# A change to a kernel

A Trainium2 kernel in Tile. Each change is traced through the code before it is run; then its result is given, and at the end why.

## The inputs

From the reference program:

~~~python
D_MODEL = 1024
BATCH = 1
SEQ = 1024
DEPTH = 1
HEAD_DIM = 64
N_HEADS_DIL = 8
N_HEADS_FOX = 8
D_DIL = N_HEADS_DIL * HEAD_DIM
D_FOX = N_HEADS_FOX * HEAD_DIM
D_MIX = D_DIL + D_FOX
D_IN = 3 * D_DIL + 3 * D_FOX + N_HEADS_FOX
DILATED_BRANCHES = ((128, 1), (512, 4), (2048, 16))
SEG = 128
BLOCK_Q = 128
N_BUCKETS = 32
MAX_DISTANCE = 2048
N_GROUPS = 4
EXPERTS_PER_GROUP = 8
N_EXPERTS = N_GROUPS * EXPERTS_PER_GROUP
TOP_K_IN_GROUP = 2
D_EXPERT = 256
EPS = 1e-6
SCALE = HEAD_DIM ** -0.5
NEG_INF = -1e30
kernel_name = "hymba_dilated_fox_hmoe_layer"
_drawn_inputs = setup_inputs
def setup_inputs(seed: int = 0) -> dict:
    key = jax.random.key(seed)
    ks = jax.random.split(key, 20)
    f32 = jnp.float32
    nrm = lambda k, shape, s: jax.random.normal(k, shape, f32) * s
    return {
        "x": nrm(ks[0], (BATCH, SEQ, D_MODEL), 1.0),
        "w_in": nrm(ks[1], (DEPTH, D_MODEL, D_IN), D_MODEL ** -0.5),
        "b_forget": 2.0 + nrm(ks[2], (DEPTH, N_HEADS_FOX), 0.5),
        "attn_norm": 1.0 + nrm(ks[3], (DEPTH, D_MODEL), 0.02),
        "out_norm_dil": 1.0 + nrm(ks[4], (DEPTH, D_DIL), 0.02),
        "out_norm_fox": 1.0 + nrm(ks[5], (DEPTH, D_FOX), 0.02),
        "w_out": nrm(ks[6], (DEPTH, D_MIX, D_MODEL), D_MIX ** -0.5),
        "ffn_norm": 1.0 + nrm(ks[7], (DEPTH, D_MODEL), 0.02),
        "w_router_group": nrm(ks[8], (DEPTH, D_MODEL, N_GROUPS), D_MODEL ** -0.5),
        "b_router_group": nrm(ks[9], (DEPTH, N_GROUPS), 0.01),
        "w_router_expert": nrm(ks[10], (DEPTH, D_MODEL, N_EXPERTS), D_MODEL ** -0.5),
        "b_router_expert": nrm(ks[11], (DEPTH, N_EXPERTS), 0.01),
        "w_expert_gate": nrm(ks[12], (DEPTH, N_EXPERTS, D_MODEL, D_EXPERT), D_MODEL ** -0.5),
        "w_expert_up": nrm(ks[13], (DEPTH, N_EXPERTS, D_MODEL, D_EXPERT), D_MODEL ** -0.5),
        "w_expert_down": nrm(ks[14], (DEPTH, N_EXPERTS, D_EXPERT, D_MODEL), D_EXPERT ** -0.5),
        "rel_bias": nrm(ks[15], (N_BUCKETS, N_HEADS_DIL), 0.5),
        "final_norm": 1.0 + nrm(ks[16], (D_MODEL,), 0.02),
    }
def setup_inputs(seed=0):
    import zlib
    import numpy as np
    out = dict(_drawn_inputs(seed))
    spreads = {}
    factors = {'out_norm_dil': 3.134,
     'out_norm_fox': 3.173,
     'ffn_norm': 2.757,
     'b_router_group': 6.914,
     'b_router_expert': 4.002,
     'final_norm': 2.867}
    for name, (base, spread) in spreads.items():
        noise = np.random.default_rng([zlib.crc32(name.encode()), seed]).standard_normal(out[name].shape)
        drawn = base * np.exp(spread * noise) if base else spread * noise
        out[name] = __import__('jax').numpy.asarray(drawn.astype(out[name].dtype))
    for name, factor in factors.items():
        out[name] = (out[name] * factor).astype(out[name].dtype)
    return out
~~~

## The kernel

This version passes the check below. Parts that the changes do not touch are left out, as marked.

~~~python
import math
from contextlib import ExitStack
import numpy as np
import concourse.bass as bass
import concourse.tile as tile
from concourse import mybir
from concourse._compat import with_exitstack
from concourse.masks import make_identity
F32 = mybir.dt.float32
F32R = mybir.dt.float32r
BF = mybir.dt.bfloat16
I32 = mybir.dt.int32
AF = mybir.ActivationFunctionType
ALU = mybir.AluOpType
AX = mybir.AxisListType
PSUM = bass.MemoryType.PSUM
DRAM = bass.MemoryType.DRAM
P = 128
T = 1024
D = 1024
NT = T // P
KT = D // P
NE = 32
FE = 256
EPS = 1e-6
NEG = -1e30
BIG = 3e38
RW = 1152
RC = 288
NR = 8
FIX1 = 1
GA = 0
KS = 1
GQ = lambda nc: nc.gpsimd
KEEP = 66
DV = 0
HS, HQ = 1, 1
EC, PL = 2, ()
LH = 0
S1 = 1
AHD = ("r2 r3", "r4 r5", "s0 r6 r7", "r8 d6", "d0 d1", "d2 d3", "r9", "d4 d5")
LATE = ("r10",)
FIX2 = 1
XF = (0, 0, 1, 1, 0, 0, 1, 2)
FSE, FSO = 25, 25
BT = 8
ORD = ((0, 1, 2, 3), (1, 2, 3, 0))
F7 = 41
NK = 3
SP = 1
OL0 = (20, 21, 22, 23)
OL1 = (20, 21, 22, 23)
LAG, LAG0 = 2, 52
AHEAD = 4
ND = 7
EV = 0
OOB = 4 * T
@with_exitstack
def hymba_layer(ctx, tc, x, w_in, b_forget, attn_norm, out_norm_dil, out_norm_fox, w_out, ffn_norm,
# ... lines 60 to 64 left out
    dram = ctx.enter_context(tc.tile_pool(name="dram", bufs=1, space=DRAM))
    const = ctx.enter_context(tc.tile_pool(name="const", bufs=1))
    bigp = ctx.enter_context(tc.tile_pool(name="bigp", bufs=4))
    ps = ctx.enter_context(tc.tile_pool(name="ps", bufs=1, space=PSUM))
    def bank(tag, bufs):
        return ps.tile([P, 512], F32, tag=tag, name=tag, bufs=bufs)
    b_s = lambda: bank("s", 3)
    b_pt = lambda: bank("pt", 2)
    b_pv = lambda: bank("pv", 1)
    b_pj = lambda: bank("pj", 2)
    R_d = dram.tile([8, RW], F32, name="R_d")
    G_d = dram.tile([8, P, RW], F32, name="G_d")
    C_d = dram.tile([8, T], F32, name="C_d")
    O_d = dram.tile([T, D], F32, name="O_d")
    XD_d = dram.tile([T, D], F32, name="XD_d")
    X2_d = dram.tile([T, D + 4], F32, name="X2_d")
    Y_d = dram.tile([2 * T, D], F32, name="Y_d")
    def bc_rows(src, n):
        return bass.AP(tensor=src.tensor, offset=src.offset, ap=[[0, P], [1, n]])
    def split(hi, lo, src, eng=None):
        ins = nc.scalar.activation(hi, src, AF.Copy)
        (eng or nc.vector).tensor_tensor(lo, src, hi, op=ALU.subtract)
        return ins
    warm = const.tile([P, 1], F32, name="warm")
    nc.vector.memset(warm, 1.0)
    nc.scalar.activation(warm, warm, AF.Sqrt)
    ident = const.tile([P, P], F32, name="ident")
    make_identity(nc, ident)
    identb = const.tile([P, P], BF, name="identb")
    nc.vector.tensor_copy(identb, ident)
    maskb = const.tile([P, P], BF, name="maskb")
    tri = const.tile([P, P], F32, name="tri")
    ones = const.tile([P, P], F32, name="ones")
    onesb = const.tile([P, P], BF, name="onesb")
    stri = const.tile([P, P], BF, name="stri")
    jp = const.tile([P, P], F32, name="jp")
    nc.gpsimd.iota(jp, pattern=[[1, P]], base=0, channel_multiplier=-1, allow_small_or_imprecise_dtypes=True)
    nc.vector.tensor_scalar(maskb, jp, 0.0, NEG, op0=ALU.is_gt, op1=ALU.mult)
    nc.vector.tensor_scalar(tri, jp, 0.0, None, op0=ALU.is_ge)
# ... lines 104 to 106 left out
    zeros = const.tile([P, P], F32, name="zeros")
    nc.vector.memset(zeros, 0.0)
    ssg = const.tile([P, 2, 4, NT], F32, name="ssg")
    rso = const.tile([P, 2, NT], F32, name="rso")
    hT = [bigp.tile([P, 4, T], F32R, tag="big", name=f"hT{i}") for i in range(4)]
    hTh = lambda kt: hT[kt // 4][:, kt % 4, :]
    hTl = lambda kt: hT[2 + kt // 4][:, kt % 4, :]
    wp = ctx.enter_context(tc.tile_pool(name="wst", bufs=1))
    raw_d, want = {}, []
    queued = []
    def hold(d, ins):
        tc.add_manual_dep(d.ins, ins.name,
                          mybir.DependencyInfo(mybir.DependencyClass.Sync, mybir.DependencyReason.DATA),
                          reason="bounded DMA backlog")
    def wload(dst, src, behind=None):
        d = nc.sync.dma_start(dst, src)
        queued.append(d.ins)
        if len(queued) > AHEAD:
            hold(d, queued[-1 - AHEAD])
        if behind is not None:
            hold(d, behind)
    NRING = 9
    def expert(i):
        q, c = divmod(i, 4)
        return 2 * q + (0, 16, 17, 1)[c]
    half = lambda tag: wp.tile([P, 2, 4, FE], F32, tag=tag, name="ring", bufs=2)
    ring = []
    def load_r(n, behind=None):
        if n >= 2 * NE:
            return
        i, h = divmod(n, 2)
        e = expert(i)
        for i, w in enumerate((w_gate, w_up)):
            wload(ring[n % NRING][:, i], w[e][h * 512:(h + 1) * 512, :].rearrange("(k p) f -> p k f", p=P), behind)
    with ExitStack() as actx:
        ap = actx.enter_context(tc.tile_pool(name="attn", bufs=1))
        gain = wp.tile([P, D], F32, tag="q2", name="gain", bufs=2)
        xpair = []
        def load_x(t):
            if t % 2 == 0:
                xpair.append(wp.tile([P, 2, D], F32, tag="q1", name="xt", bufs=2))
            xt = xpair[-1][:, t % 2]
            nc.sync.dma_start(xt, x[t * P:(t + 1) * P, :])
            return xt
        def norm_in(t, xt):
            sq = ap.tile([P, D], F32, tag="on", name="sq", bufs=1)
            ss = ap.tile([P, 1], F32, tag="nm", name="ss", bufs=8)
            nc.scalar.activation(sq, xt, AF.Square, accum_out=ss)
            rs = ap.tile([P, 1], F32, tag="nm", name="rs", bufs=8)
# ... lines 156 to 158 left out
            h = ap.tile([P, D], F32, tag="prob", name="h", bufs=4)
            nc.vector.scalar_tensor_tensor(h, xt, rs, gain, op0=ALU.mult, op1=ALU.mult)
            for g in range(2):
                tp = b_pt()
                for j in range(4):
                    kt = 4 * g + j
                    nc.tensor.transpose(tp[:, j * P:(j + 1) * P], h[:, kt * P:(kt + 1) * P], ident)
                tk = slice(t * P, (t + 1) * P)
                split(hT[g][:, :, tk], hT[2 + g][:, :, tk], tp.rearrange("p (k c) -> p k c", c=P))
        def bias_table():
            rb = ap.tile([P, P], F32, tag="pth", name="rb", bufs=3)
# ... lines 170 to 172 left out
            at = ap.tile([4, P], F32, tag="pth", name="at", bufs=3)
            nc.gpsimd.iota(at, pattern=[[1, P]], base=0, channel_multiplier=-32, allow_small_or_imprecise_dtypes=True)
            rn = ap.tile([4, P], F32, tag="pth", name="rn", bufs=3)
            nc.vector.tensor_scalar(rn, at, 0.0, NEG, op0=ALU.is_ge, op1=ALU.mult)
            nc.vector.scalar_tensor_tensor(rn, at, 8.0, rn, op0=ALU.is_lt, op1=ALU.mult)
            oh = ap.tile([P, 3, RC], F32, tag="prob", name="oh", bufs=4)
            nc.sync.dma_start(oh, onehot[0:P])
            on = ap.tile([4, 3, RC], F32, tag="prob", name="on", bufs=4)
            nc.sync.dma_start(on, onehot[P:P + 4])
            L = wp.tile([P, 3, RC], F32, tag="q1", name="L", bufs=2)
            M = ap.tile([P, RC], F32, tag="on", name="M", bufs=1)
            for d in range(3):
                bk = b_s()
                nc.tensor.matmul(bk[:, :RC], rb, oh[:, d, :], start=True, stop=False)
                nc.tensor.matmul(bk[:, :RC], rn, on[:, d, :], start=False, stop=True)
# ... lines 188 to 198 left out
        def load_w(c0, cn, kts=KT, k0=0, spare=False, eng=None, extra=0):
            raw = wp.tile([P, kts, cn + extra], F32, tag="wraw", name="wraw", bufs=2)
            rows = w_in[k0 * P:(k0 + kts) * P].rearrange("(k p) c -> p k c", p=P)
            nc.sync.dma_start(raw[:, :, 0:cn], rows[:, :, c0:c0 + cn])
            if extra:
                nc.sync.dma_start(raw[:, :, cn:], rows[:, :, 3072:3080])
                cn += extra
            if spare:
                hi = ap.tile([P, kts, cn], F32R, tag="bias", name="whi", bufs=2)
                lo = ap.tile([P, kts, cn], F32R, tag="bias", name="wlo", bufs=2)
            else:
                hl = wp.tile([P, 2, kts, cn], F32R, tag="whl", name="whl", bufs=2)
# ... lines 211 to 213 left out
        lf = ap.tile([P, 8, NT], F32, name="lf")
        bfb = ap.tile([P, 8], F32, name="bfb")
        nc.sync.dma_start(bfb, bc_rows(b_forget, 8))
        def forget_sum():
            tmp = ap.tile([P, 8, NT], F32, name="ftmp")
# ... lines 219 to 225 left out
            lfa = ap.tile([P, 8, NT], F32, name="lfa")
# ... lines 227 to 232 left out
            nct = ap.tile([64, P], F32, tag="prob", name="nct", bufs=4)
            nc.vector.tensor_scalar(nct, bk[:64, :P], -1.0, None, op0=ALU.mult)
            nc.sync.dma_start(C_d.rearrange("h (t j) -> (h t) j", j=P), nct)
        def load_v(quad):
            c0 = (1024 if quad < 2 else 2560) + (quad % 2) * 256
            return [load_w(c0, 256, 4, k0, extra=0 if quad else 8) for k0 in (0, 4)]
# ... lines 239 to 253 left out
        def new_v():
            return ap.tile([P, NT, 4, P], F32R, tag="vq", name="vq")
        def q_cols(pair):
            fox, j = divmod(pair, 4)
            return fox * 1536 + j * P
        def proj_qk(pair, wq=None):
            qb = q_cols(pair)
            both = [wp.tile([P, 2, T], F32R, tag=n, name=n, bufs=2) for n in ("q1", "q2", "k2")]
# ... lines 262 to 285 left out
        def load_bias(pair, hd):
            fox, j = divmod(pair, 4)
            h = 2 * j + hd
            bias = ap.tile([P, T], F32, tag="bias", name="bias", bufs=2)
            if fox:
                nc.sync.dma_start(bias, bass.AP(tensor=C_d.tensor, offset=C_d.offset + h * T, ap=[[0, P], [1, T]]))
            else:
                nc.sync.dma_start(G_d[h], bass.AP(tensor=R_d.tensor, offset=R_d.offset + h * RW, ap=[[0, P], [1, RW]]))
                nc.sync.dma_start(bias, bass.AP(tensor=G_d.tensor, offset=G_d.offset + h * P * RW + 127,
                                                ap=[[RW - 1, P], [1, T]]))
            return bias
        def scores(pr, fox, qk, bias, den, hd, st):
            q1, q2, k2 = qk
            for qq in range(2):
# ... lines 300 to 302 left out
                pt_ = ap.tile([P, T], F32, tag="prob", name="prob", bufs=4)
                nm = None
                for c0, n in ([(0, 384), (384, 256)] if qi == 4 else [(c, min(512, nk - c)) for c in range(0, nk, 512)]):
# ... lines 306 to 313 left out
                    nm2 = ap.tile([P, 1], F32, tag="nm", name="nm", bufs=8)
# ... lines 315 to 324 left out
        def values(pr, vq, vh, oT, hd, st):
            def trans_q(jj, qq, tp):
                diag = jj == st
                for kk in range(2):
                    kb = 2 * jj + kk
                    if diag and kk == 1:
                        if qq == 0:
                            continue
                        o = 256
                    else:
                        o = kk * 256 + qq * P
                    nc.tensor.transpose(tp[:, o:o + P], pr[qq][:, kb * P:(kb + 1) * P], ident)
            def trans(jj, tp=None):
                diag = jj == st
                if tp is None:
                    tp = b_pt()
                    trans_q(jj, 0, tp)
                trans_q(jj, 1, tp)
                n = 384 if diag else 512
                pth = ap.tile([P, 512], F32R, tag="pth", name="pth", bufs=3)
                ptl = ap.tile([P, 512], F32R, tag="ptl", name="ptl", bufs=3)
                split(pth[:, :n], ptl[:, :n], tp[:, :n])
                return pth, ptl
# ... lines 348 to 371 left out
            ol = ap.tile([64, 256], F32, tag="ol", name="ol", bufs=2)
            nc.scalar.activation(ol, pv[64:128, :256], AF.Copy)
            nc.vector.tensor_tensor(oT[hd * 64:hd * 64 + 64, st * 256:(st + 1) * 256], pv[0:64, :256], ol, op=ALU.add)
        def finish_pair(pair, oT, den):
            rden = ap.tile([P, NT, 2], F32, tag="rden", name="rden", bufs=2)
            nc.vector.reciprocal(rden, den)
            on = ap.tile([P, NT, 2, 64], F32, tag="on", name="on", bufs=1)
# ... lines 379 to 390 left out
            for t in range(NT):
                sc = ap.tile([P, P], F32, tag="sc", name="sc", bufs=2)
# ... lines 393 to 403 left out
        def load_wo(half):
            for k in range(4):
                if half == 0 and k < 2:
                    if k == 0:
                        raws = wp.tile([P, 2, D], F32, tag="whl", name="woraw2", bufs=2)
                    raw = raws[:, k]
                else:
                    raw = wp.tile([P, D], F32, tag="wraw", name="woraw", bufs=2)
# ... lines 412 to 416 left out
        def out_dil():
            load_wo(0)
            nxt = None
            xts_ = [wp.tile([P, 2, D], F32, tag=tag, name="xtd", bufs=2) for tag in ("q2", "k2")]
            ohl = wp.tile([P, 2, 2, 512], F32R, tag="q1", name="odhl", bufs=2)
            for t in range(NT + 1):
                cur = nxt
                if t < NT:
                    rows = slice(t * P, (t + 1) * P)
                    ot = wp.tile([P, 512], F32, tag="wraw", name="otd", bufs=2)
# ... lines 427 to 469 left out
        for i, _ in enumerate(g0):
# ... lines 471 to 473 left out
        gT = const.tile([P, KT], F32, name="gT")
        nc.sync.dma_start(gT, ffn_norm.rearrange("o (k p) -> p (o k)", p=P))
        gO = const.tile([P, 2, 4], F32, name="gO")
# ... lines 477 to 479 left out
        first, last = ORD[0][0], ORD[1][3]
# ... lines 481 to 483 left out
        def run_fill(upto):
            nonlocal fdone
            while fill is not None and fdone < upto:
                fdone += 1
                next(fill, None)
        def values_of(u, pr):
            p, hd, st = u
            if st == first and hd == 0:
                oTs[p] = ap.tile([P, T], F32, tag="oT", name="oT", bufs=1)
            yield from values(pr, vqs[p // 2], (p % 2) * 2 + hd, oTs[p], hd, st)
            if st == last and hd == 1:
                squares.append(finish_pair(p, oTs[p], dens[p]))
                next(squares[-1])
        nfill, fsteps, steps = 0, 1, 0
        pend = None
        squares = []
        for u in units + [None]:
            sc = iter(())
            if u is not None:
                p, hd, st = u
                if hd == 0 and st == first:
                    run_fill(999)
                    dens[p] = ap.tile([P, NT, 2], F32, tag="den", name="den", bufs=2)
                    fill, fdone, steps = None, 0, 0
                    if p == 7:
                        wo = [bigp.tile([P, 4, D], F32R, tag="big", name=f"wo{i}") for i in range(4)]
# ... lines 510 to 514 left out
                next(sc)
            if pend is not None:
                xf = XF[4 * pend[0][1] + pend[0][2]]
                if xf:
# ... lines 519 to 528 left out
            pend = (u, pr)
            if u is not None and hd == 1 and st == 1:
                nc.sync.dma_start(Y_d[p * 256:(p + 1) * 256, :].rearrange("(q r) (b c) -> q (r b) c", r=2, c=P),
                                  zeros[:, None, :].to_broadcast([P, 16, P]))
            if u is not None and p == 7 and hd == 0 and st == ORD[0][1]:
                for n, tag in enumerate(("whl", "whl")):
                    ring.append(half(tag))
                    load_r(n)
            if u is not None and hd == 0 and st == first:
                if p // 2 not in vqs:
                    wv = load_v(p // 2)
                    vqs[p // 2] = new_v()
# ... lines 541 to 553 left out
    mw = ctx.enter_context(tc.tile_pool(name="mw", bufs=1))
    rdp = ctx.enter_context(tc.tile_pool(name="rdp", bufs=1))
    def row(name, i):
        pool, tag = ((mw, "row"), (wp, "wraw"))[i % 2]
        return pool.tile([P, D + 4], F32, tag=tag, name=name, bufs=2)
    big_pair = lambda name: bigp.tile([P, 2, 2, 4, FE], F32, tag="big", name=name)
    big_gw = lambda name: bigp.tile([P, 2, 2, 2, 512], F32R, tag="big", name=name)
    pairA = big_pair("rpairA")
    gws = [big_gw("gw0")]
    rdx_ = bigp.tile([P, 2, 2, D], F32, tag="big", name="rdx")
    rdx = [rdx_[:, i] for i in range(2)]
    gws.append(big_gw("gw1"))
    q2a, q1a = half("q2"), half("q1")
    ring += [half("q2"), half("k2"), q1a, q2a, half("k2"), half("q1")]
    ring.append(pairA[:, 0])
    rdx.append(pairA[:, 1].rearrange("p i k f -> p (i k f)").rearrange("p (k d) -> p k d", k=2))
    def load_d(e, behind=None):
        if e % ND < 4:
            rd = rdp.tile([P, 2, D], F32, tag="rd", name="rd", bufs=4)
        else:
            rd = rdx[e % ND - 4]
        wload(rd, w_down[expert(e)].rearrange("(k p) f -> p k f", p=P), behind)
        raw_d[e] = rd
    def split_quarter(raw, m, eng=None):
        w, q = gws[m // 2 % 2][:, m % 2], m % 2
        src = raw[:, :, 2 * q:2 * q + 2, :].rearrange("p i k f -> p k i f")
        hi, lo = (w[:, i].rearrange("p k (i f) -> p k i f", f=FE) for i in range(2))
        split(hi, lo, src, eng)
    def split_half(n, eng=None, load=True):
        if n < 2 * NE:
            for q in range(2):
                split_quarter(ring[n % NRING], 2 * n + q, (nc.gpsimd, None)[q] if eng == 'mix' else eng)
            if n and load:
                want.append(n + NRING)
                while len(want) > (LAG if n >= LAG0 else 0):
                    load_r(want.pop(0))
    def gather(xg, src_ix):
        return nc.gpsimd.indirect_dma_start(out=xg, out_offset=None, in_=X2_d[:, :],
                                     in_offset=bass.IndirectOffsetOnAxis(ap=src_ix, axis=0),
                                     bounds_check=T - 1, oob_is_err=False)
    def trans_x(xg):
        tps = []
        for g in range(2):
            tp = b_pt()
            for j in range(4):
                kt = 4 * g + j
                nc.tensor.transpose(tp[:, j * P:(j + 1) * P], xg[:, kt * P:(kt + 1) * P], ident)
            tps.append(tp)
        return tps
    def evac_x(tp, j, g):
        side = j % 3 == 1
        xt = [x_[g][:, :, 0::3] if side else x_[g][:, :, 1:3] for x_ in (xh, xl)]
        src = lambda k: tp[:, k * P:(k + 1) * P].rearrange("p (b c) -> p b c", b=2)
        for k in range(4):
            nc.scalar.activation(xt[0][:, k], src(k), AF.Copy, scale=gT[:, 4 * g + k:4 * g + k + 1])
        for k in range(4):
            nc.vector.scalar_tensor_tensor(xt[1][:, k], src(k), gT[:, 4 * g + k:4 * g + k + 1], xt[0][:, k].bitcast(F32),
                                           op0=ALU.mult, op1=ALU.subtract)
    def after(*ins):
        st = ExitStack()
        for i in ins:
            st.enter_context(tc.issue_after(i))
        return st
    dstM = const.tile([P, 3, 8], I32, name="dstM")
    srcM = const.tile([P, 3, 8], I32, name="srcM")
    srcF = const.tile([P, 3, 2], I32, name="srcF")
    srcF0 = const.tile([P, 2], I32, name="srcF0")
    eqA = const.tile([P, 2, 8], F32, name="eqA")
    L = mw.tile([P, NT, 40], F32, name="Lg")
    mx = mw.tile([P, NT, 2, 8], F32, name="mx")
    with tc.tile_pool(name="p4", bufs=1) as p4:
        rraw = rdp.tile([P, KT, 40], F32, tag="rd", name="rraw", bufs=4)
# ... lines 626 to 629 left out
        wr = p4.tile([P, KT, 80], F32R, name="wr")
# ... lines 631 to 635 left out
        br = p4.tile([P, 40], F32, name="br")
# ... lines 637 to 639 left out
        io = const.tile([P, P], F32, name="io")
        nc.gpsimd.iota(io, pattern=[[1, P]], base=0, channel_multiplier=0, allow_small_or_imprecise_dtypes=True)
        dst1 = p4.tile([P, NT, 2], F32, name="dst1")
        nc.gpsimd.iota(dst1, pattern=[[2 * P, NT], [1, 2]], base=-OOB, channel_multiplier=2,
                       allow_small_or_imprecise_dtypes=True)
        table = b_pv()
        acc = const.tile([P, NT + 1, NE], BF, name="acc")
        nc.vector.memset(acc[:, 0, :], 0.0)
        sgn = p4.tile([P, NE], F32, name="sgn")
        nc.vector.memset(sgn, 1.0)
        for down_ in (slice(1, 16, 2), slice(16, 32, 2)):
            nc.vector.memset(acc[0:1, 0, down_], 1.0 - P)
            nc.vector.memset(sgn[:, down_], -1.0)
        tm = p4.tile([P, 2, 8], F32, name="tm")
        nc.vector.memset(tm, 0.0)
        E_k = const.tile([P, NT, 2], F32, name="E_k")
        POS = const.tile([P, NT, 2], F32, name="POS")
        VALS = const.tile([P, NT, 2, 2], F32R, name="VALS")
        rs2 = p4.tile([P, NT], F32, name="rs2")
        rms2 = p4.tile([P, NT], F32, name="rms2")
        def load_o(g):
            ot = rdp.tile([P, 4, 512], F32, tag="rd", name="ot", bufs=4)
            nc.sync.dma_start(ot, O_d[g * 512:(g + 1) * 512, 512:].rearrange("(t p) c -> p t c", p=P))
            return [ot[:, t] for t in range(4)]
        def norm_o(t, ot):
            nc.scalar.activation(ot, ot, AF.Copy, scale=rso[:, 1, t:t + 1])
            oh_ = p4.tile([P, 512], F32R, tag="oTh", name="oTh", bufs=2)
            ol_ = p4.tile([P, 512], F32R, tag="oTl", name="oTl", bufs=2)
            tp = b_pt()
            for j in range(4):
                nc.tensor.transpose(tp[:, j * P:(j + 1) * P], ot[:, j * P:(j + 1) * P], ident)
            split(oh_, ol_, tp)
            return oh_, ol_
        def load_xd(t):
            xt = row("x4", t)
            nc.sync.dma_start(xt[:, 0:D], XD_d[t * P:(t + 1) * P, :])
            return xt
        hi_done = {}
        def out_proj(t, o, x2):
            rows = slice(t * P, (t + 1) * P)
            oh_, ol_ = o
            ss = p4.tile([P, 2], F32, tag="ss", name="ss", bufs=2)
            for n in range(2):
                c = slice(n * 512, (n + 1) * 512)
                bk = b_s()
                for k in range(4):
                    ks = slice(k * P, (k + 1) * P)
                    nc.tensor.matmul(bk, oh_[:, ks], wo[2][:, k, c], start=(k == 0), stop=False)
                    nc.tensor.matmul(bk, oh_[:, ks], wo[3][:, k, c], start=False, stop=False)
# ... lines 689 to 705 left out
        def router(t, x2):
            hs = []
            for g in range(2):
# ... lines 709 to 712 left out
                hx = p4.tile([P, 4, 2, P], F32R, tag="h2", name="h2", bufs=2)
# ... lines 714 to 722 left out
            ls = p4.tile([80, 256], F32, tag="ls", name="ls", bufs=1)
# ... lines 724 to 730 left out
        V = nc.vector
        V.tensor_copy(VALS, dst1[:, :, :, None].to_broadcast([P, NT, 2, 2]))
        meta = p4.tile([P, NT, 4], F32, name="meta")
        V.memset(meta, 0.0)
        def gates():
            Q = GQ(nc)
            tl = lambda shape, name: p4.tile([P] + shape, F32, name=name)
# ... lines 738 to 758 left out
        def route(t):
            tl = lambda shape, name, dt=F32: p4.tile([P] + shape, dt, tag=name, name=name, bufs=1 if name in ("pm", "Os", "sel4") else 2)
# ... lines 761 to 778 left out
            O = tl([2, NE], "Ohot")
# ... lines 780 to 796 left out
            for k in range(2):
                po = p4.tile([P, P], F32R, tag=f"po{k}", name=f"po{k}", bufs=1)
# ... lines 799 to 802 left out
        def route_last():
            a, n = NT - 2, 2
            spare = p4.tile([P, 512], F32R, tag="oTl", name="rspare", bufs=2)
# ... lines 806 to 816 left out
            rhs = p4.tile([P, 512], F32R, tag="oTh", name="rlast", bufs=2)[:, 0:n * 2 * NE].rearrange(
# ... lines 818 to 829 left out
            O = spare[:, 0:n * 2 * NE].bitcast(F32).rearrange("p (t k e) -> p t k e", t=n, k=2)
            V.tensor_tensor(O, io[:, None, None, 0:NE].to_broadcast([P, n, 2, NE]),
                            ek[:, :, :, None].to_broadcast([P, n, 2, NE]), op=ALU.is_equal)
            Ab = p4.tile([P, n, NE], BF, name="Abl")
# ... lines 834 to 847 left out
            for i in range(n):
                for k in range(2):
                    po = p4.tile([P, P], F32R, tag=f"po{k}", name=f"po{k}", bufs=1)
# ... lines 851 to 856 left out
        def keep(n):
            for _ in range(n):
                nc.tensor.matmul(idle[:, 0:(NT - 2) * NE], onesb, acc[:, 0:NT - 2, :].rearrange("p t e -> p (t e)"),
                                 start=True, stop=True)
# ... lines 861 to 914 left out
        LO, HI, ALL = slice(0, 64), slice(64, P), slice(0, P)
        V.tensor_scalar(eqA, tab[:, 0], 0.0, None, op0=ALU.is_equal)
        V.tensor_tensor(tm[HI, 0], eqA[HI, 0], tab[LO, 1, 0], op=ALU.mult)
        off0 = p4.tile([P, 2], I32, name="off0")
# ... lines 919 to 930 left out
    def load_y():
        yys = []
        for i in range(NT // 2):
            yy = bigp.tile([P, 2, 2, D], F32, tag="big", name="fy")
            for k in range(2):
                t = 2 * i + k
                nc.sync.dma_start(yy[:, k], Y_d[2 * t * P:2 * (t + 1) * P, :].rearrange("(p k) c -> p k c", k=2))
                yys.append(yy[:, k])
        return yys
    early = {}
    def combine_kept(t, bks, ks):
        for n, bk in enumerate(bks):
            for i in ks:
                for q in range(2):
                    nc.tensor.matmul(bk, hots[i // 2][:, i % 2, t], kept[i][:, q, n * 512:(n + 1) * 512],
                                     start=False, stop=(i == NK - 1 and q == 1), skip_group_check=True)
    def second_rows(t, yy):
        bks = [(b_pt, b_pj, b_s)[t % 3]() for _ in range(2)]
        for n, bk in enumerate(bks):
            if t == 0:
                nc.tensor.matmul(bk, hots[0][:, 0, t], kept[0][:, 0, n * 512:(n + 1) * 512], start=True, stop=True)
            nc.scalar.activation(bk, yy[:, 1, n * 512:(n + 1) * 512], AF.Copy)
        return bks
    def final(yys, combine):
        if not combine:
            for yy in yys:
                nc.gpsimd.tensor_tensor(yy[:, 0, :], yy[:, 0, :], yy[:, 1, :], op=ALU.add)
        def finish_out(t):
            o, ss = yys[t][:, 0, :], sss[t]
            nc.vector.reciprocal(ss, ss)
            halves = [slice(0, D)] if t < NT - 1 else [slice(0, 512), slice(512, D)]
            for c in halves:
                (nc.gpsimd if t in PL and combine else nc.vector).scalar_tensor_tensor(
                    o[:, c], o[:, c], ss, gain_l[:, c], op0=ALU.mult, op1=ALU.mult)
                nc.sync.dma_start(out[t * P:(t + 1) * P, c], o[:, c])
        sss = []
        for t, yy in enumerate(yys):
            o = yy[:, 0, :]
            if combine:
                combine_kept(t, early[t], range(NK - 1 if t < EC else 0, NK))
                if t + 2 < NT:
                    early[t + 2] = second_rows(t + 2, yys[t + 2])
                for n, bk in enumerate(early.pop(t)):
                    c = slice(n * 512, (n + 1) * 512)
                    nc.vector.tensor_tensor(o[:, c], o[:, c], bk, op=ALU.add)
            if t:
                finish_out(t - 1)
            ss = mo.tile([P, 1], F32, tag="fss", name="fss", bufs=3)
            if t < NT - 1:
                nc.scalar.activation(yy[:, 1, :], o, AF.Square, accum_out=ss)
            else:
                s2 = [mo.tile([P, 1], F32, tag="gate", name="fs2", bufs=2) for _ in range(2)]
                for n in range(2):
                    c = slice(n * 512, (n + 1) * 512)
                    nc.scalar.activation(yy[:, 1, c], o[:, c], AF.Square, accum_out=s2[n])
                nc.vector.tensor_tensor(ss, s2[0], s2[1], op=ALU.add)
            nc.scalar.activation(ss, ss, AF.Sqrt, scale=1.0 / D, bias=epsT)
            sss.append(ss)
        finish_out(NT - 1)
    mo = ctx.enter_context(tc.tile_pool(name="mo", bufs=1))
    xh, xl = ([mo.tile([P, 4, 4, 64], F32R, name=f"{n}{g}") for g in range(2)] for n in ("xh", "xl"))
    def gate_up(gu, c0, h):
        for k in range(4):
            kt = 4 * h + k
            wh, wl = (gws[h][:, k // 2, i, k % 2] for i in range(2))
            ah, al = (a[h][:, k].rearrange("p b c -> p (b c)")[:, c0:c0 + P] for a in (xh, xl))
            nc.tensor.matmul(gu, ah, wh, start=(kt == 0), stop=False)
            nc.tensor.matmul(gu, ah, wl, start=False, stop=False)
            nc.tensor.matmul(gu, al, wh, start=False, stop=(kt == KT - 1))
    def gate_cols(parts):
        gs = mo.tile([P, 2], F32, tag="gate", name="gate", bufs=2)
        for to, xg, rows, first, mask in parts:
            g = gs[to]
            nc.scalar.activation(g[:, 0:1], xg[rows, D:D + 1], AF.Copy, scale=1.0 if mask is None else mask[rows])
            nc.vector.tensor_scalar(g[:, 1:2], xg[rows, D + 2:D + 3], first[rows], xg[rows, D + 1:D + 2],
                                    op0=ALU.mult, op1=ALU.add)
        return gs
    def act_mul(gu, gs):
        sg = mo.tile([P, FE], F32, tag="sg", name="sg", bufs=1)
        nc.scalar.activation(sg, gu[:, 0:256], AF.Silu, scale=gs[:, 0:1])
        nc.vector.scalar_tensor_tensor(sg, sg, gs[:, 1:2], gu[:, 256:512], op0=ALU.mult, op1=ALU.mult)
        return sg
    def trans_h(hm):
        tp = b_pv()
        for j in range(2):
            nc.tensor.transpose(tp[:, j * P:(j + 1) * P], hm[:, j * P:(j + 1) * P], ident)
        ht = mo.tile([P, 256], F32, tag="ht", name="ht", bufs=1)
        nc.scalar.activation(ht, tp[:, :256], AF.Copy)
        return ht
    def down(ht, rd, parts):
        bks = []
        for n in range(2):
            bks.append(b_s())
            for j in range(2):
                nc.tensor.matmul(bks[n], ht[:, j * P:(j + 1) * P], rd[:, j, n * 512:(n + 1) * 512],
                                 start=(j == 0), stop=(j == 1))
        for of, xg, rows, w in parts:
            for n in range(2):
                y = xg[rows, n * 512:(n + 1) * 512]
                if w is None:
                    nc.vector.tensor_tensor(y, y, bks[n][of], op=ALU.add)
                else:
                    nc.vector.scalar_tensor_tensor(y, y, w[rows], bks[n][of], op0=ALU.mult, op1=ALU.add)
    def scatter(y, dst_ix):
        return nc.gpsimd.indirect_dma_start(out=Y_d[:, :], out_offset=bass.IndirectOffsetOnAxis(ap=dst_ix, axis=0),
                                     in_=y, in_offset=None, bounds_check=2 * T - 1, oob_is_err=False)
    def overflow_list():
# ... lines 1038 to 1042 left out
        lim = mo.tile([NE, 7], F32, name="lim")
        nc.gpsimd.iota(lim, pattern=[[P, 7]], base=P, channel_multiplier=0, allow_small_or_imprecise_dtypes=True)
        more = mo.tile([NE, 7], F32, name="more")
        nc.vector.tensor_tensor(more, cb[:NE, 0:7], lim, op=ALU.is_gt)
        ov = mo.tile([NE, 1], F32, name="ov")
        nc.vector.tensor_reduce(ov, more, axis=AX.X, op=ALU.add)
        desc = mo.tile([NE, 1], F32, name="desc")
        nc.vector.tensor_scalar(desc, cb[:NE, NO:NO + 1], 0.0, None, op0=ALU.is_gt)
        cm = mo.tile([NE, NO], BF, name="cm")
# ... lines 1052 to 1054 left out
        shb = mo.tile([NE, NE], BF, name="shb")
# ... lines 1056 to 1060 left out
        conf = mo.tile([NE, 1], F32, name="conf")
        nc.vector.tensor_scalar(conf, pc[:NE, 0:1], 1.5 * P, None, op0=ALU.is_gt)
        nc.vector.tensor_tensor(ov, ov, conf, op=ALU.add)
        ovb = mo.tile([NE, NO], BF, name="ovb")
# ... lines 1065 to 1069 left out
        stt = mo.tile([NE, 1], F32, name="stt")
        nc.vector.tensor_copy(stt, sb_[:NE, 0:1])
        en = mo.tile([NE, 1], F32, name="en")
# ... lines 1073 to 1075 left out
        ind = mo.tile([NE, NO], BF, name="ind")
        nc.vector.scalar_tensor_tensor(ind, io[:NE, 0:NO], en, i1, op0=ALU.is_lt, op1=ALU.mult)
        vals = mo.tile([NE, 4, P], BF, tag="ht", name="vals", bufs=1)
        nc.gpsimd.iota(vals[:, 0, :], pattern=[[0, P]], base=0, channel_multiplier=1, allow_small_or_imprecise_dtypes=True)
        nc.vector.tensor_copy(vals[:, 1, :], stt.to_broadcast([NE, P]))
        nc.vector.tensor_copy(vals[:, 2, :], conf.to_broadcast([NE, P]))
        nc.vector.tensor_copy(vals[:, 3, :], desc.to_broadcast([NE, P]))
        yield None
        lb_ = b_pj()
        rows = [vals[:, 0, :], vals[:, 1, :], onesb[:NE], vals[:, 2, :], vals[:, 3, :]]
        for i, v in enumerate(rows):
            nc.tensor.matmul(lb_[:, i * NO:(i + 1) * NO], v, ind, start=True, stop=True)
        yield None
        lst = ones[:, 0:5 * NO].rearrange("p (i r) -> p i r", r=NO)
        nc.vector.tensor_copy(lst, lb_[:, 0:5 * NO].rearrange("p (i r) -> p i r", r=NO))
        nov = mo.tile([P, 1], F32, name="nov")
        nc.vector.tensor_reduce(nov, lst[:, 2, :], axis=AX.X, op=ALU.add)
        novi = mo.tile([P, 1], I32, name="novi")
        nc.vector.tensor_copy(novi, nov)
        rr = mo.tile([P, 1], F32, name="rr")
        nc.vector.memset(rr, 0.0)
        over.extend((lst, novi, rr))
    RI = (0, 2, 1)
    def gsrc(j):
        if j < 5 and j % 3 == 0:
            return srcF0[:, j // 3:j // 3 + 1]
        return (srcF if j < 5 else srcM)[:, RI[j % 3], j // 3:j // 3 + 1]
    hts = {}
    xgs = [row(f"xg{i}", i) for i in range(4)] + [mo.tile([P, D + 4], F32, name="xg4")]
    NX = len(xgs)
    gd = [gather(xgs[j], gsrc(j)) for j in range(NX)]
    for i, op in enumerate(LATE):
        (load_r if op[0] == "r" else load_d)(int(op[1:]), gd[GA].ins if i >= LH else None)
    for g, tp in enumerate(trans_x(xgs[0])):
        evac_x(tp, 0, g)
    par = mo.tile([P, 3, 8], I32, name="par")
    nc.vector.tensor_scalar(par, dstM, 1, None, op0=ALU.bitwise_and)
    firstM = mo.tile([P, 3, 8], F32, name="firstM")
    nc.vector.tensor_scalar(firstM, par, 0, None, op0=ALU.is_equal)
    mkA = mo.tile([P, 2, 8], F32, name="mkA")
    nc.vector.tensor_scalar(mkA, eqA, -1.0, 1.0, op0=ALU.mult, op1=ALU.add)
    fA1 = mo.tile([P, 8], F32, name="fA1")
    nc.vector.tensor_copy(fA1, firstM[:, 1])
    nc.vector.memset(fA1[0:64], 1.0)
    epsT = mo.tile([P, 1], F32, name="epsT")
    nc.vector.memset(epsT, EPS)
    tok0 = mo.tile([P, NT], F32, name="tok0")
    nc.gpsimd.iota(tok0, pattern=[[P, NT]], base=0, channel_multiplier=0, allow_small_or_imprecise_dtypes=True)
    srcL = mo.tile([P, NK], F32, name="srcL")
    rel = mo.tile([P, NK, NT], F32, name="rel")
    kept, hots, over = [], [], []
    NO = 24
    nob = mo.tile([P, NO], BF, name="nob")
    nc.vector.memset(nob, -1.0)
    hms = {}
    ET = mybir.EngineType
    with tc.manual_schedule(engines={ET.PE, ET.Pool, ET.Activation, ET.DVE}):
        def job(i):
            q, c = divmod(i, 4)
            x0, xq, x1 = (xgs[(3 * q + k) % NX] for k in range(3))
            f0, f1, fq = (firstM[:, k, q:q + 1] for k in range(3))
            m0, m1 = (mkA[:, k, q:q + 1] for k in range(2))
            e0, e1 = (eqA[:, k, q:q + 1] for k in range(2))
            return ((((ALL, x0, ALL, f0, m0),), ((ALL, x0, ALL, f0),), 64),
                    (((LO, x0, HI, f0, e0), (HI, xq, HI, fq, None)), ((LO, x0, HI, None), (HI, xq, HI, fq)), 128),
                    (((LO, xq, LO, fq, None), (HI, x1, LO, f1, e1)), ((LO, xq, LO, fq), (HI, x1, LO, f1)), 0),
                    (((ALL, x1, ALL, f1, m1),), ((ALL, x1, ALL, fA1[:, q:q + 1]),), 64))[c]
        def finish(i, ht):
            q, c = divmod(i, 4)
            j = 3 * q + c - 1
            if c and 0 < j < 3 * 8 - 4:
                gather(xgs[(j + 4) % NX], gsrc(j + 4))
            down(ht, raw_d.pop(i), job(i)[1])
            if c:
                y = xgs[j % NX][:, 0:D]
                if j < 3 * 7:
                    sc = scatter(y, dstM[:, RI[c - 1], q:q + 1])
                    if j >= 3 * 7 - HS:
                        hold(sc, queued[-HQ])
                else:
                    if i == NE - 2:
                        hts[0] = trans_h(hms.pop(NE - 1))
                    yk = wp.tile([P, 2, D], F32R, tag=("q1", "k2", "q1")[c - 1], name="yk", bufs=2)
                    for n in range(2):
                        cc = slice(n * 512, (n + 1) * 512)
                        split(yk[:, 0, cc], yk[:, 1, cc], y[:, cc])
                    kept.append(yk)
            if i + ND < NE:
                load_d(i + ND)
        def token_onehot(i):
            if i % 2 == 0:
                hots.append(wp.tile([P, 2, NT, P], F32R, tag=("k2", "q2")[i // 2], name="oh", bufs=2))
            nc.vector.tensor_tensor(hots[i // 2][:, i % 2], io[:, None, :].to_broadcast([P, NT, P]),
                                    rel[:, i, :, None].to_broadcast([P, NT, P]), op=ALU.is_equal)
        for e in range(NE):
# ... lines 1171 to 1176 left out
            gu = b_pj()
            cols, _, c0 = job(e)
            gs = gate_cols(cols)
            gate_up(gu, c0, 0)
            split_half(2 * e + 2)
            if e == NE - 1:
                finish(e - 2, ht)
            if e:
                ht = trans_h(hms.pop(e - 1))
            tps = None
            if e % 4 != 2 and e + 1 < NE:
                j = 3 * ((e + 1) // 4) + (e + 1) % 4
                tps = trans_x(xgs[j % NX])
                evac_x(tps[0], j, 0)
            if e in OL0:
                next(ol_steps, None)
            gate_up(gu, c0, 1)
            if tps and EV == 0:
                evac_x(tps[1], j, 1)
            hms[e] = act_mul(gu, gs)
            if tps and EV == 1:
                evac_x(tps[1], j, 1)
            if SP == 0:
                split_half(2 * e + 3)
            if e in OL1:
                next(ol_steps, None)
            if 0 < e < NE - 2:
                finish(e - 1, ht)
            if tps and EV == 2:
                evac_x(tps[1], j, 1)
            if NE - 1 - NK <= e < NE - 1:
                token_onehot(e - (NE - 1 - NK))
            if SP == 1:
                split_half(2 * e + 3)
        finish(NE - 2, ht)
        yys = load_y()
        for t in range(EC):
            early[t] = second_rows(t, yys[t])
            combine_kept(t, early[t], (0,))
        finish(NE - 1, hts[0])
        for t in range(EC):
            combine_kept(t, early[t], (1,))
        gain_l = rdp.tile([P, D], F32, tag="rd", name="gain_l", bufs=4)
# ... lines 1220 to 1224 left out
    with tc.For_i(0, n_over, 1):
# ... lines 1226 to 1233 left out
        es = mo.tile([P, 5], F32, name="es")
        nc.vector.tensor_reduce(es, s16, axis=AX.X, op=ALU.add)
        off = mo.tile([P, 1], F32, name="off")
        nc.vector.tensor_tensor(off, rr, es[:, 1:2], op=ALU.subtract)
        nc.vector.tensor_tensor(off, off, es[:, 3:4], op=ALU.subtract)
        nc.vector.tensor_scalar(off, off, float(P), float(P), op0=ALU.mult, op1=ALU.add)
        ei = mo.tile([P, 1], I32, name="ei")
# ... lines 1241 to 1243 left out
        for h in range(2):
            r = half("q2")
            for i, w in enumerate((w_gate, w_up)):
                nc.sync.dma_start(r[:, i], w[bass.ds(e_reg, 1), h * 512:(h + 1) * 512, :]
                                  .rearrange("o (k p) f -> p (o k) f", p=P))
            for q in range(2):
                split_quarter(r, 2 * h + q)
        ovd = rdp.tile([P, 2, D], F32, tag="rd", name="ovd", bufs=4)
        nc.sync.dma_start(ovd, w_down[bass.ds(e_reg, 1)].rearrange("o (k p) f -> p (o k) f", p=P))
        pq = tri[:, 32:48].rearrange("p (t k) -> p t k", k=2)
        pc = mo.tile([P, 2], F32, name="pc")
# ... lines 1255 to 1262 left out
        for g in range(2):
            po = rdp.tile([P, 8, P], F32R, tag="rd", name="po2", bufs=4)
# ... lines 1265 to 1267 left out
            for i in range(8):
                nc.tensor.matmul(tb2[:, 0:2], po[:, i], VALS[:, g * 4 + i // 2, i % 2, :],
                                 start=(g + i == 0), stop=(g == 1 and i == 7))
        t2 = mo.tile([P, 1], F32, name="t2")
        nc.vector.tensor_copy(t2, tb2[:, 0:1])
        d2 = mo.tile([P, 1], I32, name="d2")
        nc.vector.tensor_scalar(d2, t2, float(OOB), None, op0=ALU.add)
        c2 = mo.tile([P, 1], I32, name="c2")
        c2b = mo.tile([P, 1], I32, name="c2b")
        nc.vector.tensor_scalar(c2, d2, 1, None, op0=ALU.logical_shift_right)
        f2 = mo.tile([P, 1], F32, name="f2")
        nc.vector.tensor_scalar(c2b, d2, 1, None, op0=ALU.bitwise_and)
        nc.vector.tensor_scalar(f2, c2b, 0, None, op0=ALU.is_equal)
        gather(xgs[0], c2)
        for g, tp in enumerate(trans_x(xgs[0])):
            evac_x(tp, 0, g)
        gu = b_pj()
# ... lines 1285 to 1305 left out
_INS = ["x", "w_in", "b_forget", "attn_norm", "out_norm_dil", "out_norm_fox", "w_out", "ffn_norm",
        "w_router_group", "b_router_group", "w_router_expert", "b_router_expert",
        "w_expert_gate", "w_expert_up", "w_expert_down", "rel_bias", "final_norm"]
def kernel(**inputs):
# ... lines 1310 to 1313 left out
    for name in _INS:
        a = np.ascontiguousarray(inputs[name])
        arrays[f"in_{name}"] = a
        args.append(nc.dram_tensor(f"in_{name}", a.shape, mybir.dt.from_np(a.dtype), kind="ExternalInput").ap())
    oh = _bias_onehot()
    arrays["bias_onehot"] = oh
    args.append(nc.dram_tensor("bias_onehot", oh.shape, F32, kind="ExternalInput").ap())
    args.append(nc.dram_tensor("out_0", (1, T, D), F32, kind="ExternalOutput").ap())
# ... lines 1322 to 1326 left out
~~~

## The check

Each version is built for the chip and then run in the instruction-level simulator with its race detector on. The run must end, and the outputs must be finite and agree with the reference within bounds. A version can fail by a data race, a semaphore race, a deadlock, NaN or inf, wrong values, a read of memory that it has not written, or a refusal by the build. The simulator fills memory that was never written with NaN and refuses most reads of bytes that still belong to an earlier tile. Tile gives a tile its slot at its first write; tiles of one tag take their slots in the order in which the code first writes them, while other ready work may be reordered; a deadlock over slots is found when the kernel is built.

## Change 1, to the kernel above

~~~diff
--- before.py
+++ after.py
@@ -38,8 +38,8 @@
 EC, PL = 2, ()
 LH = 0
 S1 = 1
-AHD = ("r2 r3", "r4 r5", "s0 r6 r7", "r8 d6", "d0 d1", "d2 d3", "r9", "d4 d5")
-LATE = ("r10",)
+AHD = ("r2 r3", "r4 r5", "s0 r6 r7", "r8 d6", "d0 d1", "d2 d3", "", "d4 d5")
+LATE = ("r9",)
 FIX2 = 1
 XF = (0, 0, 1, 1, 0, 0, 1, 2)
 FSE, FSO = 25, 25
@@ -125,7 +125,7 @@
             hold(d, queued[-1 - AHEAD])
         if behind is not None:
             hold(d, behind)
-    NRING = 9
+    NRING = 8
     def expert(i):
         q, c = divmod(i, 4)
         return 2 * q + (0, 16, 17, 1)[c]
@@ -565,7 +565,7 @@
     gws.append(big_gw("gw1"))
     q2a, q1a = half("q2"), half("q1")
     ring += [half("q2"), half("k2"), q1a, q2a, half("k2"), half("q1")]
-    ring.append(pairA[:, 0])
+    dhi = pairA[:, 0].rearrange("p i k f -> p (i k f)").rearrange("p (k d) -> p k d", k=2).bitcast(F32R)
     rdx.append(pairA[:, 1].rearrange("p i k f -> p (i k f)").rearrange("p (k d) -> p k d", k=2))
     def load_d(e, behind=None):
         if e % ND < 4:
@@ -1010,20 +1010,48 @@
         nc.scalar.activation(sg, gu[:, 0:256], AF.Silu, scale=gs[:, 0:1])
         nc.vector.scalar_tensor_tensor(sg, sg, gs[:, 1:2], gu[:, 256:512], op0=ALU.mult, op1=ALU.mult)
         return sg
-    def trans_h(hm):
+    def trans_h(hm, in_three=False):
         tp = b_pv()
         for j in range(2):
             nc.tensor.transpose(tp[:, j * P:(j + 1) * P], hm[:, j * P:(j + 1) * P], ident)
+        if in_three:
+            hh = mo.tile([P, 256], F32R, tag="ht", name="hh", bufs=1)
+            hl = L.rearrange("p t e -> p (t e)")[:, 0:256].bitcast(F32R)
+            split(hh, hl, tp[:, :256])
+            return hh, hl
         ht = mo.tile([P, 256], F32, tag="ht", name="ht", bufs=1)
         nc.scalar.activation(ht, tp[:, :256], AF.Copy)
         return ht
+    def down_split(rd, j):
+        split(dhi[:, j], rd[:, j].bitcast(F32R), rd[:, j])
+    def residual(parts):
+        (_, xg, rows, w), = parts
+        bks = [b_s() for _ in range(2)]
+        for n, bk in enumerate(bks):
+            nc.scalar.activation(bk, xg[rows, n * 512:(n + 1) * 512], AF.Copy, scale=w)
+        return bks
+    def project(ht, rd, bks=None):
+        first, bks = bks is None, bks or [b_s() for _ in range(2)]
+        for n, bk in enumerate(bks):
+            c = slice(n * 512, (n + 1) * 512)
+            for j in range(2):
+                js = slice(j * P, (j + 1) * P)
+                if isinstance(ht, tuple):
+                    lo = rd[:, j, c].bitcast(F32R)
+                    trio = ((ht[0], dhi[:, j, c]), (ht[0], lo), (ht[1], dhi[:, j, c]))
+                else:
+                    trio = ((ht, rd[:, j, c]),)
+                for i, (a, w) in enumerate(trio):
+                    nc.tensor.matmul(bk, a[:, js], w, start=first and j + i == 0,
+                                     stop=(j == 1 and i == len(trio) - 1), skip_group_check=not first)
+        return bks
+    def evict(bks, parts):
+        (_, xg, rows, _), = parts
+        for n, bk in enumerate(bks):
+            nc.scalar.activation(xg[rows, n * 512:(n + 1) * 512], bk, AF.Copy)
     def down(ht, rd, parts):
-        bks = []
-        for n in range(2):
-            bks.append(b_s())
-            for j in range(2):
-                nc.tensor.matmul(bks[n], ht[:, j * P:(j + 1) * P], rd[:, j, n * 512:(n + 1) * 512],
-                                 start=(j == 0), stop=(j == 1))
+        add(project(ht, rd), parts)
+    def add(bks, parts):
         for of, xg, rows, w in parts:
             for n in range(2):
                 y = xg[rows, n * 512:(n + 1) * 512]
@@ -1140,12 +1168,23 @@
                     (((LO, x0, HI, f0, e0), (HI, xq, HI, fq, None)), ((LO, x0, HI, None), (HI, xq, HI, fq)), 128),
                     (((LO, xq, LO, fq, None), (HI, x1, LO, f1, e1)), ((LO, xq, LO, fq), (HI, x1, LO, f1)), 0),
                     (((ALL, x1, ALL, f1, m1),), ((ALL, x1, ALL, fA1[:, q:q + 1]),), 64))[c]
+        through_psum = lambda i: i % 4 in (0, 3) and i < NE - 1
+        in_three = lambda i: i % 4 == 0
         def finish(i, ht):
+            finish_b(i, finish_a(i, ht))
+        def finish_a(i, ht, bks=None):
             q, c = divmod(i, 4)
             j = 3 * q + c - 1
             if c and 0 < j < 3 * 8 - 4:
                 gather(xgs[(j + 4) % NX], gsrc(j + 4))
-            down(ht, raw_d.pop(i), job(i)[1])
+            return project(ht, raw_d.pop(i), bks)
+        def finish_b(i, bks):
+            q, c = divmod(i, 4)
+            j = 3 * q + c - 1
+            if through_psum(i):
+                evict(bks, job(i)[1])
+            else:
+                add(bks, job(i)[1])
             if c:
                 y = xgs[j % NX][:, 0:D]
                 if j < 3 * 7:
@@ -1177,17 +1216,25 @@
             gu = b_pj()
             cols, _, c0 = job(e)
             gs = gate_cols(cols)
+            base = None
+            if in_three(e):
+                down_split(raw_d[e], 0)
+            elif e and in_three(e - 1):
+                down_split(raw_d[e - 1], 1)
+                base = residual(job(e - 1)[1])
             gate_up(gu, c0, 0)
             split_half(2 * e + 2)
             if e == NE - 1:
                 finish(e - 2, ht)
             if e:
-                ht = trans_h(hms.pop(e - 1))
+                ht = trans_h(hms.pop(e - 1), in_three(e - 1))
             tps = None
             if e % 4 != 2 and e + 1 < NE:
                 j = 3 * ((e + 1) // 4) + (e + 1) % 4
                 tps = trans_x(xgs[j % NX])
                 evac_x(tps[0], j, 0)
+            if e and e % 4 == 0:
+                base = residual(job(e - 1)[1])
             if e in OL0:
                 next(ol_steps, None)
             gate_up(gu, c0, 1)
@@ -1200,14 +1247,20 @@
                 split_half(2 * e + 3)
             if e in OL1:
                 next(ol_steps, None)
+            bks = None
             if 0 < e < NE - 2:
-                finish(e - 1, ht)
+                bks = finish_a(e - 1, ht, base)
+                if not through_psum(e - 1):
+                    finish_b(e - 1, bks)
+                    bks = None
             if tps and EV == 2:
                 evac_x(tps[1], j, 1)
             if NE - 1 - NK <= e < NE - 1:
                 token_onehot(e - (NE - 1 - NK))
             if SP == 1:
                 split_half(2 * e + 3)
+            if bks:
+                finish_b(e - 1, bks)
         finish(NE - 2, ht)
         yys = load_y()
         for t in range(EC):
~~~

### Trace

1. The hunks in order.
   - AHD and LATE: r9 moves from slot 6 of AHD to LATE, r10 leaves LATE, and slot 6 becomes "".
   - `NRING` goes from 9 to 8.
   - `pairA[:, 0]` leaves the ring and becomes `dhi`, [P, 2, 1024] F32R.
   - `trans_h` gains a two-tile form: `hh` (tag "ht") and `hl` (first 256 words of `L`).
   - `down_split`, `residual`, `project`, `evict` and `add` are new; PSUM tag "s" has 3 banks.
   - `finish` becomes `finish_a` and `finish_b`.
   - The expert loop gains splits, `base`, and a deferred `finish_b`.

2. Ring indices. The ring holds two "whl" halves and six others, which is 8 entries, so `ring[n % NRING]` stays in range. r8 now maps to ring[0], and AHD lists "s0 r6 r7" before "r8 d6", so half 0 is split before it is overwritten. r9 maps to ring[1]; the old LATE r10 also mapped to 10 % 9 = 1. The first loop trip calls `split_half(2)`, which appends 10, then `split_half(3)` appends 11. No n is missed after LATE's 9. At the end, n = 55 appends 63 and n = 56 appends 64, which `load_r` drops. With LAG 2, 63 is popped at n = 57 and needs half 55, split one expert earlier. The sequence is complete. The code that parses the AHD strings, "" included, is left out.

3. Is `dhi` legal and free? `pairA[:, 0]` is 2·4·256 = 2048 words, regrouped as 2 × 1024, and `bitcast` keeps 4 bytes. No load targets that half now; `rdx` uses `pairA[:, 1]`. Plane 0 is written at e = 4k and plane 1 at e = 4k+1. Both are read by `project` at e = 4k+1, and the next write is at e = 4k+4. The first writes precede the first read.

4. Does the in-place split lose data? `split(dhi[:, j], rd[:, j].bitcast(F32R), rd[:, j])` has ScalarE copy rd first; VectorE then computes rd − hi over the same addresses element by element, with no shift. The three products use hi·hi, hi·lo and lo·hi, both operands F32R. Each rd is split once, and `raw_d[e]` is still present at e and e+1, since the pop is in `finish_a(e)` at e+1. For e = 28 the pop is at e = 29. This holds at both ends.

5. Do the types of `ht` match? `in_three(e - 1)` gives a tuple for experts 0, 4, ..., 28. At e = 31 `finish(e - 2, ht)` gets expert 29, a plain tile; 30 and 31 are plain as well. Tag "ht" has one buffer: expert e−1's tile is written after expert e−2's `project` has been issued, also at e = 31. `hl` takes 256 of the 320 words of `L`; any later reader of `L` would be in left-out lines (gates, route, the overflow loop).

6. Are the residual operands single-part and full height? `through_psum` selects i % 4 of 0 and 3, whose parts are (ALL, x, ALL, w), with w a [P, 1] fp32 column. A ScalarE Copy with such a scale already occurs in `gate_cols`. The write to PSUM is fp32, which is allowed. `evict` reads PSUM and writes SBUF.

7. Is x current when `residual` reads it? Trip e = 4: job 3 uses x1, to whose LO rows job 2 added its HI rows in `finish_b(2)` at e = 3. Trip e = 1: job 0 reads x0, and job 1 adds to x0 at e = 2, after the evict closing e = 1. No write falls between the residual and its evict. For e = 28, job 27 has the same shape as job 3.

8. Gather against the delayed scatter. `finish_a(3)` has j = 2 and gathers into xgs[6 % 5 = 1], whose scatter (j = 1) was issued by `finish_b(2)`. Scatter j = 2 comes at the end of e = 4. The gather into xgs[2] comes with i = 5, j = 3, at e = 6, so it follows. For j = 20 the scatter is held on `queued[-1]`, a load whose own needs are earlier splits. No cycle appears.

9. Can the three "s" banks block? At e = 4 the base takes two, and `project` reuses them through `bks`. The evict ends the trip. At e = 5 the next residual takes the third and a first, both waiting only on ScalarE or VectorE reads already issued. `project(1)` at e = 2 similarly takes earlier banks. `load_d(i + ND)` is now behind the evict, but it waits on the accesses to the old weights and, through `hold`, on an earlier load. The printed order is acyclic. Which banks `overflow_list` takes for `cb`, `pc` and `sb_` at e = 20 to 23 is left out; only `lb_ = b_pj()` is seen.

10. Do matmuls without start add to the ScalarE seed? The Trainium skill's PSUM page says that ScalarE writes do not set written-bits, and that a matmul without first_mm adds only where the bit is set. For e = 4 onwards, the banks were last filled by `project` over all 512 columns and 128 partitions, so the bits are set; base banks never clear them. At e = 1 no `project` has run. The last printed earlier "s" user is `out_proj`, whose `bk` is full-width with `start=(k == 0)`, which sets all bits. A later partial-width user with start, in a bank that the residual takes, would clear the rest, and then the residual would be lost in those columns for expert 0's rows. The banks of `router`, `route`, `route_last` and `idle` are in left-out lines, so the printed text neither shows nor excludes this. `second_rows` relies on the same property and primes only the "pt" banks at t = 0.

11. Do other callers of `down` keep their meaning? `add(project(ht, rd), parts)` gives first = True, start at j = 0, stop at j = 1, as before. When `bks` is given, `skip_group_check` is set and no start is issued.

12. Weighing. Indices, slots, gather order and the operand forms close on printed lines. The riskiest new access is the first accumulation onto the seeded "s" banks at e = 1; the full-width `out_proj` matmul is the printed line that closes it, subject to unseen users of that tag. Wrong values would be the form of failure if one of those left bits clear. The forecast is a pass with moderate confidence.

Verdict before the run: it passes the check (chance of passing: 60 in 100).

### Result

The version deadlocked.

~~~text
DeadlockException: Deadlock detected!
Tile gain_l_10662 (needed by I-10663, InstDMACopy from kernel.py::1274) is waiting for a slot of tag 'rd' of pool 'rdp' (bufs=4); all of that tag's slots are held by rd_10058, rd_10153, rd_9853, rd_9958.
Tile oh_10387 (needed by I-10388, InstTensorTensor from kernel.py::1207) is waiting for a slot of tag 'k2' of pool 'wst' (bufs=2); all of that tag's slots are held by ring_6650, ring_6651.
Tile fy_10614 (needed by I-10615, InstDMACopy from kernel.py::937) is waiting for a slot of tag 'big' of pool 'bigp' (bufs=4); all of that tag's slots are held by fy_10611, gw0_6644, gw1_6646, rpairA_6643.
If the tiles on a line above must be live at the same time, raise bufs= for their tag or give some of them another tag.
  line 1375, in kernel: with tile.TileContext(nc) as tc:
~~~

## Trying a fix

The middle line of the message names the fault: `oh_10387`, the first tile of `token_onehot`, waits for tag "k2", both slots held by `ring_6650` and `ring_6651`. From the construction of `ring` these are entries 3 and 6. With `NRING = 9` the last half in entry 3 was 57, split in trip 27. With `NRING = 8`, the line that set this off, the last halves there are 59 and 62. `split_half(59)` stands after `token_onehot(0)` in trip 28, 62 comes in trip 30, and VectorE keeps printed order under `manual_schedule`, so neither slot can be released. The waits of `gain_l_10662` and `fy_10614` on "rd" and "big" follow from the stalled trips. The one-hot needs a slot free before trip 28: entries 0 and 1, tag "whl", end with halves 56 and 57 in trip 27. This also leaves "k2" for the later `yk`.

~~~diff
--- before.py
+++ after.py
@@ -1204,5 +1204,5 @@
         def token_onehot(i):
             if i % 2 == 0:
-                hots.append(wp.tile([P, 2, NT, P], F32R, tag=("k2", "q2")[i // 2], name="oh", bufs=2))
+                hots.append(wp.tile([P, 2, NT, P], F32R, tag=("whl", "q2")[i // 2], name="oh", bufs=2))
             nc.vector.tensor_tensor(hots[i // 2][:, i % 2], io[:, None, :].to_broadcast([P, NT, P]),
                                     rel[:, i, :, None].to_broadcast([P, NT, P]), op=ALU.is_equal)
~~~

Halves 56 and 57 are split before trip 28, so "whl" has a free slot of at least the same 8 KiB per partition. The "q2" entries end with 58 and 61 before trip 30; "q1" and "k2" end with 60, 63, 59 and 62 before the `yk` tiles, the first of which comes in trip 31. No total grows. A second fault may show once the build ends: partial-width users of the "s" banks in left-out lines could clear written-bits under a `residual` seed. A pass is somewhat more likely than not. Chance of passing: 70 in 100.

The patched version was refused by the build.

~~~text
DOES NOT COMPILE: [INTERNAL_ERROR] [NCC_INLA001] Unhandled exception with message: === BIR verification failed ===
Reason: Instruction output is consumed by FP32r matmult I-7976 but is not rounded to FP32r
Instruction: I-7095
Opcode: DMACopy
Instruction Source: (DMACopy: I-7095)Source Kernel "kernel:"File "kernel.py",line 122
Output index: 0
Argument AP:
Access Pattern: [[4096,128],[1024,2],[1,1024]]
Offset: 2048
Memory Location: {rpairA_6643}@SB<0,22176>(128x16384)#Internal DebugInfo: <rpairA_6643||[128, 2, 2, 4, 256]>
[cut]
~~~

### A second try, on top of the first

The deadlock is gone; it had hidden a refusal by the build. The output of DMACopy I-7095 is 2 × 1024 words at offset 2048 of `rpairA_6643`, which is `pairA[:, 1]`, likely the "d6" preload. FP32r matmul I-7976 is likely a product of `project` that reads `dhi`, the other half, through `bitcast(F32R)`. The change made one tile hold raw F32 weights and an FP32r operand. The same slip stands in `rd[:, j].bitcast(F32R)`, whose tile is filled by DMA, and in `hl`, a view of the F32 tile `L`. The message is cut. In this patch each operand gets a tile written only by rounding instructions. An F32R tile in the place of `pairA` holds both halves of the split; `rdx` loses an entry, `ND` becomes 6 and "d6" leaves `AHD`. `hl` gets its own tile in the slot of `L`.

~~~diff
--- before.py
+++ after.py
@@ -39,5 +39,5 @@
 LH = 0
 S1 = 1
-AHD = ("r2 r3", "r4 r5", "s0 r6 r7", "r8 d6", "d0 d1", "d2 d3", "", "d4 d5")
+AHD = ("r2 r3", "r4 r5", "s0 r6 r7", "r8", "d0 d1", "d2 d3", "", "d4 d5")
 LATE = ("r9",)
 FIX2 = 1
@@ -53,5 +53,5 @@
 LAG, LAG0 = 2, 52
 AHEAD = 4
-ND = 7
+ND = 6
 EV = 0
 OOB = 4 * T
@@ -559,5 +559,5 @@
     big_pair = lambda name: bigp.tile([P, 2, 2, 4, FE], F32, tag="big", name=name)
     big_gw = lambda name: bigp.tile([P, 2, 2, 2, 512], F32R, tag="big", name=name)
-    pairA = big_pair("rpairA")
+    dhl = bigp.tile([P, 2, 2, D], F32R, tag="big", name="dhl")
     gws = [big_gw("gw0")]
     rdx_ = bigp.tile([P, 2, 2, D], F32, tag="big", name="rdx")
@@ -566,6 +566,5 @@
     q2a, q1a = half("q2"), half("q1")
     ring += [half("q2"), half("k2"), q1a, q2a, half("k2"), half("q1")]
-    dhi = pairA[:, 0].rearrange("p i k f -> p (i k f)").rearrange("p (k d) -> p k d", k=2).bitcast(F32R)
-    rdx.append(pairA[:, 1].rearrange("p i k f -> p (i k f)").rearrange("p (k d) -> p k d", k=2))
+    dhi, dlo = dhl[:, 0], dhl[:, 1]
     def load_d(e, behind=None):
         if e % ND < 4:
@@ -620,5 +619,5 @@
     srcF0 = const.tile([P, 2], I32, name="srcF0")
     eqA = const.tile([P, 2, 8], F32, name="eqA")
-    L = mw.tile([P, NT, 40], F32, name="Lg")
+    L = mw.tile([P, NT, 40], F32, tag="Lg", name="Lg", bufs=1)
     mx = mw.tile([P, NT, 2, 8], F32, name="mx")
     with tc.tile_pool(name="p4", bufs=1) as p4:
@@ -1017,5 +1016,5 @@
         if in_three:
             hh = mo.tile([P, 256], F32R, tag="ht", name="hh", bufs=1)
-            hl = L.rearrange("p t e -> p (t e)")[:, 0:256].bitcast(F32R)
+            hl = mw.tile([P, 256], F32R, tag="Lg", name="hl", bufs=1)
             split(hh, hl, tp[:, :256])
             return hh, hl
@@ -1024,5 +1023,5 @@
         return ht
     def down_split(rd, j):
-        split(dhi[:, j], rd[:, j].bitcast(F32R), rd[:, j])
+        split(dhi[:, j], dlo[:, j], rd[:, j])
     def residual(parts):
         (_, xg, rows, w), = parts
@@ -1038,5 +1037,5 @@
                 js = slice(j * P, (j + 1) * P)
                 if isinstance(ht, tuple):
-                    lo = rd[:, j, c].bitcast(F32R)
+                    lo = dlo[:, j, c]
                     trio = ((ht[0], dhi[:, j, c]), (ht[0], lo), (ht[1], dhi[:, j, c]))
                 else:
~~~

After the patch every FP32r operand of `project` lies in a tile declared F32R and written only by `split`. `dhl` has the 16 KiB of `pairA` and `hl` fits the slot of `L`, so no total grows. With six buffers, `load_d(6)` follows `project(0)`, and experts 28 to 31 still find distinct ones. Remaining risks are a left-out line that names `pairA` or reads `L` late, and the written-bits under the seeds of `residual`. A pass is more likely than not. Chance of passing: 66 in 100.

The patched version passed the check.

The pass confirms both patches together. "whl" for the first one-hot stands, and so does an F32R tile for both halves of the split. `hl` and `dlo` were never tried apart. The patched version was not run on a chip. The faults are cured. Given up are the third `rdx` entry, the seventh weight buffer and the "d6" preload. The first try asks for a slot free before trip 28, which is too strict: one released in trip 28 ahead of `token_onehot(0)` would do, and half 58 is split there. So the tag order in `ring +=` may have been another place to mend the deadlock.

## Why change 1 failed

The first fault is decided by Tile's slot rule together with written order on the engines that `tc.manual_schedule` names, DVE among them. The code and the message give both.

The second fault has a rule of its own, which the build's message gives for this DMA: raw F32 weights that a DMA copies in from a kernel input are not rounded to FP32r, and the build refuses them in a tile that an FP32r matmul consumes. `bitcast` relabels words and rounds nothing. The DMA named there writes the half of the tile that `rdx` uses, beside `dhi`. If I-7976 reads `dhi`, which is likely but not printed, a view on one half does not part it from raw loads into the other in this check. Before the change, `pairA` carried only F32 weights and fed no FP32r matmul directly.

On a chip. The build stops while the instructions are being ordered, so no program exists and nothing reaches a chip.

The trace in hindsight. Step 2 stopped too early. Its index arithmetic holds, but it assumed that a ring entry matters only to the ring. Six of the eight entries are slots of the tags "q2", "k2" and "q1", which `hots` and `yk` reuse later. Listing halves 56 to 63 against `ring[0]` to `ring[7]` and then walking trip 28 would have shown the cycle.

No step visited `token_onehot`. Step 9 called the printed order acyclic after looking only at PSUM banks and `load_d`, and step 12 said that slots close on printed lines; both are false.

Steps 3 and 4 let the second fault through. Step 3 took "`bitcast` keeps 4 bytes" as enough for a legal `dhi`, and step 4 took "both operands F32R" from the views. Neither asked which instructions write those tiles, a DMA of F32 weights among them.

Step 10 left the seeded "s" banks open. The patched version keeps `residual` and its outputs agreed with the reference, so in this run the seeds did no harm beyond the bounds; the left-out users of that tag remain unseen.

To carry over. When a change alters the length of a ring whose entries are tagged slots reused later, recompute which item is last in each entry and check, on each manually scheduled engine, that its last reader is written before the first write of the tile that takes over the slot. When a change views a tile as F32R for a matmul, check for each writer of that tile whether it rounds to F32R; a DMA of raw F32 weights from a kernel input into any part of it does not.
